# A change to a kernel

A Trainium2 kernel in raw Bass for eight cores. Each change is traced through the code before it is run; then its result is given, and at the end why.

## The inputs

From the reference program:

~~~python
D_MODEL = 1024
BATCH = 2
SEQ = 16384
DEPTH = 1
MEM_LEN = 256
POOL_WIDTH = D_MODEL // 2
POOL_WINDOWS = (2, 4, 8, 16)
POOL_GROUPS = len(POOL_WINDOWS)
POOL_GROUP_WIDTH = POOL_WIDTH // POOL_GROUPS
DIFF_HEADS = 4
DIFF_HEAD_DIM = 64
DIFF_V_DIM = 2 * DIFF_HEAD_DIM
Q_WIDTH = DIFF_HEADS * 2 * DIFF_HEAD_DIM
ATTN_WIDTH = DIFF_HEADS * DIFF_V_DIM
MIX_WIDTH = POOL_WIDTH + ATTN_WIDTH
IN_PROJ_WIDTH = POOL_WIDTH + 2 * Q_WIDTH + ATTN_WIDTH + MIX_WIDTH
Q_BLOCK = 128
ROPE_THETA = 10000.0
CROSS_HEADS = 4
CROSS_HEAD_DIM = D_MODEL // CROSS_HEADS
D_FF = 4 * D_MODEL
NORM_EPS = 1e-6
NEG_BIG = -1e30
def setup_inputs(seed: int = 0) -> dict:
    key = jax.random.key(seed)
    ks = jax.random.split(key, 24)
    f32 = jnp.float32
    def nrm(k, shape, scale):
        return jax.random.normal(k, shape, f32) * scale
    def gain(k, shape):
        return 1.0 + 0.02 * jax.random.normal(k, shape, f32)
    L = DEPTH
    return {
        "x": jax.random.normal(ks[0], (BATCH, SEQ, D_MODEL), f32),
        "mem": jax.random.normal(ks[1], (BATCH, MEM_LEN, D_MODEL), f32),
        "g_mix": gain(ks[2], (L, D_MODEL)),
        "w_in": nrm(ks[3], (L, D_MODEL, IN_PROJ_WIDTH), D_MODEL ** -0.5),
        "w_pool": nrm(ks[4], (L, POOL_GROUPS, POOL_GROUP_WIDTH, POOL_GROUP_WIDTH), POOL_GROUP_WIDTH ** -0.5),
        "pool_scale": gain(ks[5], (L, POOL_WIDTH)),
        "lambda_q1": nrm(ks[6], (L, DIFF_HEAD_DIM), 0.1),
        "lambda_k1": nrm(ks[7], (L, DIFF_HEAD_DIM), 0.1),
        "lambda_q2": nrm(ks[8], (L, DIFF_HEAD_DIM), 0.1),
        "lambda_k2": nrm(ks[9], (L, DIFF_HEAD_DIM), 0.1),
        "g_subln": gain(ks[10], (L, DIFF_V_DIM)),
        "w_out": nrm(ks[11], (L, MIX_WIDTH, D_MODEL), MIX_WIDTH ** -0.5),
        "g_cross": gain(ks[12], (L, D_MODEL)),
        "g_mem": gain(ks[13], (L, D_MODEL)),
        "w_cq": nrm(ks[14], (L, D_MODEL, D_MODEL), D_MODEL ** -0.5),
        "w_ckv": nrm(ks[15], (L, D_MODEL, 2 * D_MODEL), D_MODEL ** -0.5),
        "w_co": nrm(ks[16], (L, D_MODEL, D_MODEL), D_MODEL ** -0.5),
        "g_mlp": gain(ks[17], (L, D_MODEL)),
        "w_up": nrm(ks[18], (L, D_MODEL, D_FF), D_MODEL ** -0.5),
        "w_down": nrm(ks[19], (L, D_FF, D_MODEL), D_FF ** -0.5),
        "g_final": gain(ks[20], (D_MODEL,)),
    }
~~~

## The kernel

This version passes the check below. Parts that the changes do not touch are left out, as marked.

~~~python
import math
import numpy as np
import concourse.bass as bass
import concourse.mybir as mybir
from concourse.bass_utils import run_bass_kernel_spmd
F32 = mybir.dt.float32
BF16 = mybir.dt.bfloat16
I32 = mybir.dt.int32
U8 = mybir.dt.uint8
ALU = mybir.AluOpType
AF = mybir.ActivationFunctionType
AX = mybir.AxisListType
D = 1024
CH = 512
NCORE = 8
CPB = 4
HALO = 16
MEM = 256
DFF = 4096
EPS = 1e-6
LAM_INIT = 0.8 - 0.6 * math.exp(0.0)
TWO_PI = 2.0 * math.pi
CW1 = 6.28125
CW2 = TWO_PI - CW1
PI_LO = 3.1415925
ESZ = {F32: 4, BF16: 2, I32: 4, U8: 1}
class Sig:
    def __init__(self, sem, by=1):
        self.sem, self.by, self.n, self.at, self.counted = sem, by, 0, {}, False
    def up(self, *key):
        self.n += self.by
        self.at[key] = self.n
        return self.by
    def v(self, *key):
        return self.at[key] if self.counted else 1
    def total(self):
        return max(self.at.values()) if self.counted else 1
class Dry:
    def then_inc(self, sem, by):
        return self
    def wait_ge(self, sem, value):
        return self
    def op(self, *args, **kw):
        return self
    matmul = transpose = activation = tensor_tensor = tensor_scalar = tensor_copy = op
    scalar_tensor_tensor = reciprocal = reduce_sum = memset = dma_start = op
def build(S):
    NCH = S // CH
    M = NCH // CPB
    NT = S // 128
    nc = bass.Bass("TRN2", target_bir_lowering=False)
    def din(name, shape):
        return nc.dram_tensor(name, list(shape), F32, kind="ExternalInput").ap()
# ... lines 54 to 56 left out
    NPOS = 2 * NCH + CH
# ... lines 58 to 79 left out
    out_d = nc.dram_tensor("out", [M * CH, D], F32, kind="ExternalOutput").ap()
    KTs = nc.dram_tensor("KTs", [4, 128, S], BF16, kind="Internal").ap()
    Vs = nc.dram_tensor("Vs", [4, 128, NT, 128], BF16, kind="Internal").ap()
    Lscr = nc.dram_tensor("Lscr", [4, CH], F32, kind="Internal").ap()
    Rscr = nc.dram_tensor("Rscr", [2, CH], F32, kind="Internal").ap()
# ... lines 85 to 97 left out
    CK, CV, QU, GS, OUT, CQ, CO, UP, DN = 0, 1, 2, 3, 4, 5, 6, 7, 11
# ... lines 99 to 104 left out
    wbf = [nc.dram_tensor("wbf_" + sd[0], [128, 8, 1024], BF16, kind="Internal").ap()
           for sd in slab_defs]
    SB_BYTES = 212800
    from contextlib import ExitStack
    with ExitStack() as es:
        big = es.enter_context(nc.sbuf_tensor("big", [128, SB_BYTES], U8))
        psum = es.enter_context(nc.psum_tensor("psum", [128, 4096], F32))
        sigs = []
        def sig(name, by=1):
            s = Sig(es.enter_context(nc.semaphore(name)), by)
            sigs.append(s)
            return s
        def ring(name, n, by=1):
            return [sig(name + str(k), by) for k in range(n)]
# ... lines 119 to 132 left out
        def ps(k):
            return psum[:, k * 512:(k + 1) * 512]
        def psb(k):
            return psum[:, k * 512:(k + 1) * 512].bitcast(BF16)
# ... lines 137 to 165 left out
        NSL = 2
# ... lines 167 to 206 left out
        NKV = 2
        ktb = [sb([128, 1024], BF16) for _ in range(NKV)]
        vtb = [sb([128, 8, 128], BF16) for _ in range(NKV)]
        NPT = 8
        ptb = [sb([128, 2, CH], BF16) for _ in range(NPT)]
        assert top[0] == stage_top + 24 * 1024
        Os = [sb([128, CH], F32) for _ in range(2)]
# ... lines 214 to 253 left out
        ld_qu = sig("ld_qu", 16)
        ld_pos = sig("ld_pos", 16)
        ld_q = sig("ld_q", 16)
        ld_slab = ring("ld_slab", NSL, 16)
        ld_kt = ring("ld_kt", NKV, 16)
        ld_vt = ring("ld_vt", NKV, 16)
        st_out = ring("st_out", 2, 16)
        v_const = sig("v_const")
        a_lam = sig("a_lam")
        a_st = sig("a_stats")
        v_st = sig("v_stats")
        a_prep = sig("a_prep")
        v_xn = sig("v_xn")
        p_tr = sig("p_tr")
        a_tr = sig("a_tr")
        v_tr = sig("v_tr")
        p_mem = sig("p_mem")
        a_mem = sig("a_mem")
        v_mem = sig("v_mem")
        v_wkv = sig("v_wkv")
        v_ang = sig("v_ang")
        a_sin = sig("a_sin")
        v_tab = sig("v_tab")
        p_k = sig("p_k")
        v_rope = sig("v_rope")
        g_rope = sig("g_rope")
        p_v = sig("p_v")
        a_v = sig("a_v")
        p_q = sig("p_q")
        p_u = sig("p_u")
        a_u = sig("a_u")
        v_u = sig("v_u")
        p_g = sig("p_g")
        a_g = sig("a_g")
        g_win = sig("g_win")
        v_z = sig("v_z")
        p_pool = sig("p_pool")
        v_pool = sig("v_pool")
        p_qk = sig("p_qk")
        a_exp = sig("a_exp")
        v_mask = sig("v_mask")
        p_pv = sig("p_pv")
        v_ev = sig("v_evac")
        st_L = sig("st_L", 16)
        ld_L = sig("ld_L", 16)
        v_rec = sig("v_recip")
        st_R = sig("st_R", 16)
        ld_R = sig("ld_R", 16)
        v_o = sig("v_o")
        g_sq = sig("g_osq")
        p_ss = sig("p_ss")
        a_rs = sig("a_rs")
        v_y = sig("v_y")
        p_res = sig("p_res")
        v_res = sig("v_res")
        p_cq = sig("p_cq")
        a_cq = sig("a_cq")
        v_cq = sig("v_cq")
        p_cs = sig("p_cs")
        a_cs = sig("a_cs")
        p_cl = sig("p_cl")
        a_cl = sig("a_cl")
        p_co = sig("p_co")
        v_co = sig("v_co")
        p_up = sig("p_up")
        a_up = sig("a_up")
        v_up = sig("v_up")
        p_dn = sig("p_dn")
        v_dn = sig("v_dn")
        a_fin = sig("a_fin")
        v_out = sig("v_out")
        GB = [3, 4, 5, 6]
        TRB = [7, 0]
        NB = [0, 1, 2, 3]
        FB = [1, 2]
        OB, LB, XB = (4, 5), 6, 7
        LAG = 2
        def s_of(i, hh, kt):
            return hh * n_kt(i) + kt
        def q0_of(i, kt):
            return max(0, (kt - 16 * (M - 1 - i)) // 4) * 128
        def n_kt(i):
            return 16 * (M - i)
        def kv0(i, hh):
            return sum(8 * (M - k) for k in range(i)) + hh * 2 * (M - i)
        def ssq_kt(i, hh):
            return 30 if hh == 2 and i + 1 < M else min(n_kt(i) - 2, 24)
        def last_of_slab(n):
            i, s = slab_seq[n]
            if s == CK or s == CV:
                return p_mem, (("k", 7), ("v", 3))[s]
            if s == GS:
                return p_g, (i, 7)
            if s == CQ:
                return p_cq, (i, 7)
            if s >= DN:
                return p_dn, (i, s - DN, 7)
            if s >= UP:
                return p_up, (i, 8 * (s - UP) + 7)
            return p_res, ("C" if s == OUT else "D", i, 7)
        def kv_last(n):
            i = next(k for k in range(M) if n < kv0(k + 1, 0))
            return i, 8 * (n - kv0(i, 0)) + 7
        def slab_load(h, i, s):
            n = slab_no[i, s]
            if i == 0:
                h.wait_ge(cv_w[s].sem, cv_w[s].total())
            if n >= NSL:
                done, key = last_of_slab(n - NSL)
                h.wait_ge(done.sem, done.v(*key))
            h.dma_start(out=slabs[n % NSL], in_=wbf[s]).then_inc(ld_slab[n % NSL].sem, ld_slab[n % NSL].up(n))
        def kv_load(h, n, hh, kb):
            if n >= NKV and n >= kv0(kv_last(n)[0], 0) + NKV:
                h.wait_ge(p_pv.sem, p_pv.v(*kv_last(n - NKV)))
            sl = n % NKV
            h.dma_start(out=ktb[sl], in_=KTs[hh, :, kb * 1024:(kb + 1) * 1024]).then_inc(
                ld_kt[sl].sem, ld_kt[sl].up(n))
            h.dma_start(out=vtb[sl], in_=Vs[hh, :, kb * 8:(kb + 1) * 8, :]).then_inc(
                ld_vt[sl].sem, ld_vt[sl].up(n))
        def load_xa(h, c):
            sl = c % 2
            if c >= 2:
                h.wait_ge(v_xn.sem, v_xn.v("A", c - 2, 3))
            h.dma_start(out=xa[sl], in_=xb[c * CH:(c + 1) * CH, :].rearrange(
                "(t p) d -> p t d", p=128)).then_inc(ld_xa[sl].sem, ld_xa[sl].up(c))
        def load_xB(h, i):
            sl = i % 2
            if i < 2:
                h.wait_ge(v_xn.sem, v_xn.v("A", NCH - 2 + i, 3))
            else:
                h.wait_ge(st_out[sl].sem, st_out[sl].v(i - 2))
            rows, halo = (ld_xB[sl], ld_xH) if i >= 1 else (ld_x0, ld_h0)
            h.dma_start(out=xB[sl], in_=xo[i].rearrange("(t p) d -> p t d", p=128)).then_inc(rows.sem, rows.up(i))
            if i >= 1:
                h.wait_ge(v_xn.sem, v_xn.v("B", i - 1, 4))
            h.dma_start(out=xH, in_=xh[i]).then_inc(halo.sem, halo.up(i))
        def q_store(h, j, n):
            h.wait_ge(g_rope.sem, g_rope.v("B", j, n))
            if j >= 1 and n == 0:
                h.wait_ge(p_pv.sem, p_pv.v(j - 1, 4 * n_kt(j - 1) - 1))
            for a in range(4):
                hh, r0 = 2 * (n // 2) + a // 2, 64 * (a % 2) + 32 * (n % 2)
                h.dma_start(out=qT[r0:r0 + 32, hh, :], in_=qP[n][32 * a:32 * a + 32, :]).then_inc(
                    ld_q.sem, ld_q.up(j, n, a))
        def sums_out(h, i, hh):
            h.wait_ge(v_ev.sem, v_ev.v(i, hh, 2))
            h.dma_start(out=Lscr, in_=Ls[0:128:32, :]).then_inc(st_L.sem, st_L.up(i, hh))
            h.wait_ge(st_L.sem, st_L.v(i, hh))
            h.dma_start(out=Lc, in_=Lscr.rearrange("r (p a) -> p r a", a=4)).then_inc(ld_L.sem, ld_L.up(i, hh))
        def recips_out(h, i, hh):
            h.wait_ge(v_rec.sem, v_rec.v(i, hh, "lam"))
            h.dma_start(out=Rscr.rearrange("r (p a) -> p r a", a=4), in_=Rc).then_inc(st_R.sem, st_R.up(i, hh))
        def recips_in(h, i, hh):
            h.wait_ge(st_R.sem, st_R.v(i, hh))
            if hh >= 1:
                h.wait_ge(v_o.sem, v_o.v(i, hh - 1, 1))
            h.dma_start(out=Rb, in_=Rscr[None, :, :].broadcast_to([128, 2, CH])).then_inc(ld_R.sem, ld_R.up(i, hh))
        def sp_prog(h):
# ... lines 412 to 422 left out
            for c in range(NCH):
# ... lines 424 to 437 left out
                for n in range(4):
                    h.wait_ge(g_rope.sem, g_rope.v("A", c, n))
                    for a in range(4):
                        hh, r0 = 2 * (n // 2) + a // 2, 64 * (a % 2) + 32 * (n % 2)
                        h.dma_start(out=KTs[hh, r0:r0 + 32, c * CH:(c + 1) * CH],
                                    in_=kst[sl][n][32 * a:32 * a + 32, :]).then_inc(st_k[sl].sem, st_k[sl].up(c, n, a))
                h.wait_ge(a_v.sem, a_v.v(c, 3))
# ... lines 445 to 453 left out
            h.wait_ge(v_z.sem, v_z.v(0, 3, 1))
            for kb in range(NKV):
                kv_load(h, kb, 0, kb)
            for i in range(M):
# ... lines 458 to 460 left out
                nb = 2 * (M - i)
                for b in range(NKV, 4 * nb):
                    hp, k = b // nb - 1, b % nb
                    kv_load(h, kv0(i, 0) + b, b // nb, k)
# ... lines 465 to 489 left out
                if i + 1 < M:
                    h.wait_ge(p_dn.sem, p_dn.v(i, 0, 7))
                    for kb in range(NKV):
                        kv_load(h, kv0(i + 1, 0) + kb, 0, kb)
                slab_load(h, i, DN + 2)
# ... lines 495 to 497 left out
        def group(h, out, pairs):
            n = len(pairs)
            for k, (l, r) in enumerate(pairs):
                ins = h.matmul(out, lhsT=l, rhs=r, start=(k == 0), stop=(k == n - 1))
            return ins
        def pe_prog(h):
            h.wait_ge(ld_id.sem, ld_id.total())
            def front(c, t):
                h.wait_ge(v_xn.sem, v_xn.v("A", c, t))
                if t >= 2:
                    h.wait_ge(a_tr.sem, a_tr.v("A", c, t - 2))
                elif c >= 1:
                    h.wait_ge(a_tr.sem, a_tr.v("A", c - 1, t + 2))
                for fc in range(8):
                    ins = h.transpose(out=psb(t % 2)[:, fc * 128:fc * 128 + 128],
                                      in_=xnA[t][:, fc * 128:(fc + 1) * 128], identity=ident)
                ins.then_inc(p_tr.sem, p_tr.up("A", c, t))
            def memory_tr(k):
                h.wait_ge(v_xn.sem, v_xn.v("M", 0, k))
                h.wait_ge(a_tr.sem, a_tr.v("A", NCH - 1, k + 2))
                for fc in range(8):
                    ins = h.transpose(out=psb(k)[:, fc * 128:fc * 128 + 128],
                                      in_=memxn[k][:, fc * 128:(fc + 1) * 128], identity=ident)
                ins.then_inc(p_tr.sem, p_tr.up("M", 0, k))
            for t in range(4):
                front(0, t)
# ... lines 524 to 576 left out
        def prep_pe(h, j, t):
            P = 128 if t < 4 else 4 * HALO
            h.wait_ge(v_xn.sem, v_xn.v("B", j, t))
            if t >= 1:
                h.wait_ge(v_tr.sem, v_tr.v("B", j, t - 1))
            for fc in range(8):
                ins = h.transpose(out=psb(XB)[:, fc * 128:fc * 128 + P],
                                  in_=xnB[t % 4][0:P, fc * 128:(fc + 1) * 128], identity=ident[0:P, 0:P])
            ins.then_inc(p_tr.sem, p_tr.up("B", j, t))
        def q_pe(h, j, m):
            if m == 1:
                h.wait_ge(v_rope.sem, v_rope.v("B", j, 0))
            for n in (2 * m, 2 * m + 1):
                q1_pe(h, j, n)
        def q1_pe(h, j, n):
            group(h, ps(FB[n % 2]), [(wqu[:, kc, n * 128:(n + 1) * 128], hTN[:, kc, :]) for kc in range(8)]).then_inc(
                p_q.sem, p_q.up(j, n))
        def gates_pe(h, j):
            w = slab_wait(h, j, GS)
            for gc in range(8):
                if gc >= 4:
                    h.wait_ge(a_g.sem, a_g.v(j, gc - 4))
                group(h, ps(NB[gc % 4]), [(w[:, kc, gc * 128:(gc + 1) * 128], hTN[:, kc, :]) for kc in range(8)]).then_inc(
                    p_g.sem, p_g.up(j, gc))
        def u_pe(h, j):
            for g in range(4):
                if g >= 2:
                    h.wait_ge(a_u.sem, a_u.v(j, g - 2))
                    h.wait_ge(v_u.sem, v_u.v(j, g - 2))
                else:
                    h.wait_ge(a_g.sem, a_g.v(j, 5 + 2 * g))
                group(h, ps(NB[2 * (g % 2)]),
                      [(wqu[:, kc, 512 + g * 128:512 + (g + 1) * 128], hTN[:, kc, :]) for kc in range(8)])
                group(h, ps(NB[2 * (g % 2) + 1])[:, 0:4 * HALO],
                      [(wqu[:, kc, 512 + g * 128:512 + (g + 1) * 128], hTh[:, kc, :]) for kc in range(8)]).then_inc(
                    p_u.sem, p_u.up(j, g))
        def tr_pe(h, key, i, t, xn, P):
            h.wait_ge(v_xn.sem, v_xn.v(key, i, t))
            for fc in range(8):
                ins = h.transpose(out=psb(TRB[t % 2])[:, fc * 128:fc * 128 + P],
                                  in_=xn[0:P, fc * 128:(fc + 1) * 128], identity=ident[0:P, 0:P])
            ins.then_inc(p_tr.sem, p_tr.up(key, i, t))
        def resid_pe(h, key, i, srcT, w, m):
            for n in range(8):
                t, hf = n // 2, n % 2
                if n >= 4:
                    h.wait_ge(v_res.sem, v_res.v(key, i, n - 4))
                group(h, ps(GB[n % 4]), [(srcT[:, kc, t * 128:(t + 1) * 128], w[:, kc, hf * 512:(hf + 1) * 512])
                                         for kc in range(8)]).then_inc(p_res.sem, p_res.up(key, i, n))
                if n == 3 or n == 5:
                    tr_pe(h, key, i, t - 1, xnB[t - 1], 128)
            if i + 1 < M:
                if m == 1:
                    h.wait_ge(v_rope.sem, v_rope.v("B", i + 1, 0))
                q1_pe(h, i + 1, 2 * m)
            h.wait_ge(a_tr.sem, a_tr.v(key, i, 0))
            tr_pe(h, key, i, 2, xnB[2], 128)
            if i + 1 < M:
                q1_pe(h, i + 1, 2 * m + 1)
            h.wait_ge(v_tr.sem, v_tr.v(key, i, 1))
            tr_pe(h, key, i, 3, xnB[3], 128)
        def slab_wait(h, i, s):
            n = slab_no[i, s]
            h.wait_ge(ld_slab[n % NSL].sem, ld_slab[n % NSL].v(n))
            return slabs[n % NSL]
        def unit_pe(h, i):
            gT = gTs[i % 2]
            NK = n_kt(i)
            def qk(hh, kt):
                n, k8, sl = kv0(i, hh) + kt // 8, kt % 8, s_of(i, hh, kt) % 2
                q0 = q0_of(i, kt)
                if k8 == 0:
                    h.wait_ge(ld_kt[n % NKV].sem, ld_kt[n % NKV].v(n))
                if kt == 0 and hh == 0:
                    h.wait_ge(ld_q.sem, ld_q.v(i, 3, 3))
                if s_of(i, hh, kt) >= 2:
                    h.wait_ge(a_exp.sem, a_exp.v(i, s_of(i, hh, kt) - 2))
                elif i >= 1:
                    h.wait_ge(v_dn.sem, v_dn.v(i - 1, 2 * kt + 1))
                else:
                    h.wait_ge(a_u.sem, a_u.v(0, 2 + kt))
                    h.wait_ge(v_u.sem, v_u.v(0, 2 + kt))
                for cpt in range(2):
                    ins = h.matmul(ps(2 * sl + cpt)[:, q0:512],
                                   lhsT=ktb[n % NKV][64 * cpt:64 * (cpt + 1), k8 * 128:(k8 + 1) * 128],
                                   rhs=qT[64 * cpt:64 * (cpt + 1), hh, q0:512], start=True, stop=True,
                                   tile_position=(64 * cpt, 0))
                ins.then_inc(p_qk.sem, p_qk.up(i, s_of(i, hh, kt)))
            def pv(hh, kt):
                n, k8, s_ = kv0(i, hh) + kt // 8, kt % 8, s_of(i, hh, kt)
                q0 = q0_of(i, kt)
                if k8 == 0:
                    h.wait_ge(ld_vt[n % NKV].sem, ld_vt[n % NKV].v(n))
                if kt >= NK - 16:
                    h.wait_ge(v_mask.sem, v_mask.v(i, hh, kt))
                else:
                    h.wait_ge(a_exp.sem, a_exp.v(i, s_))
                for cpt in range(2):
                    if kt == 0 and hh >= 1:
                        h.wait_ge(v_ev.sem, v_ev.v(i, hh - 1, cpt))
                    elif kt == 0 and i >= 1:
                        h.wait_ge(v_dn.sem, v_dn.v(i - 1, OB[cpt]))
                    elif kt == 0:
                        h.wait_ge(v_mem.sem, v_mem.v(3))
                    ins = h.matmul(ps(OB[cpt])[:, q0:512], lhsT=vtb[n % NKV][:, k8, :],
                                   rhs=ptb[s_ % NPT][:, cpt, q0:512], start=(kt == 0), stop=(kt == NK - 1))
                if kt % 4 == 3:
                    if kt == 3 and hh >= 1:
                        h.wait_ge(v_ev.sem, v_ev.v(i, hh - 1, 2))
                    elif kt == 3 and i >= 1:
                        h.wait_ge(v_dn.sem, v_dn.v(i - 1, LB))
                    for pr in range(2):
                        for qd in range(4):
                            ins = h.matmul(ps(LB)[32 * qd:32 * qd + 32, q0:512], lhsT=ones[:, 0:32],
                                           rhs=ptb[(s_ - 3 + 2 * pr + qd // 2) % NPT][:, qd % 2, q0:512],
                                           start=(kt == 3 and pr == 0), stop=(kt == NK - 1 and pr == 1),
                                           tile_position=(0, 32 * qd), skip_group_check=True)
                ins.then_inc(p_pv.sem, p_pv.up(i, s_))
            def ssq(hp):
                h.wait_ge(g_sq.sem, g_sq.v(i, hp))
                if hp == 0:
                    h.wait_ge(v_pool.sem, v_pool.v(i, 3))
                else:
                    h.wait_ge(a_rs.sem, a_rs.v(i, hp - 1, 0))
                if hp == 1 and i + 1 < M:
                    h.wait_ge(v_tr.sem, v_tr.v("B", i + 1, 4))
                h.matmul(ps(XB), lhsT=ones32, rhs=osq, start=True, stop=True).then_inc(p_ss.sem, p_ss.up(i, hp))
            def pool_out(g):
                h.wait_ge(v_z.sem, v_z.v(i, g, 1))
                if g >= 1:
                    h.wait_ge(v_pool.sem, v_pool.v(i, g - 1))
                elif i >= 1:
                    h.wait_ge(v_dn.sem, v_dn.v(i - 1, XB))
                h.matmul(ps(XB), lhsT=wpool[:, g, :], rhs=zT[:, g, :], start=True, stop=True).then_inc(
                    p_pool.sem, p_pool.up(i, g))
            steps = [(hh, kt) for hh in range(4) for kt in range(NK)]
            for s_, (hh, kt) in enumerate(steps):
                qk(hh, kt)
                if hh == 0 and 8 <= kt < 12:
                    if kt == 8:
                        h.wait_ge(ld_wp.sem, ld_wp.total())
                    pool_out(kt - 8)
                if hh == 2 and i + 1 < M and 3 <= kt <= 11 and (kt - 3) % 2 == 0:
                    if kt == 3:
                        h.wait_ge(a_rs.sem, a_rs.v(i, 0, 0))
                    prep_pe(h, i + 1, (kt - 3) // 2)
                if hh >= 1 and kt == ssq_kt(i, hh):
                    ssq(hh - 1)
                if s_ >= LAG:
                    pv(*steps[s_ - LAG])
            for s_ in range(len(steps) - LAG, len(steps)):
                pv(*steps[s_])
            if i + 1 < M:
                for b in range(2):
                    h.wait_ge(a_exp.sem, a_exp.v(i, 4 * NK - 2 + b))
                gates_pe(h, i + 1)
            ssq(3)
            if i + 1 < M:
                u_pe(h, i + 1)
            h.wait_ge(v_y.sem, v_y.v(i, 3))
            h.wait_ge(a_exp.sem, a_exp.v(i, 4 * NK - 1))
            if i + 1 < M:
                h.wait_ge(v_u.sem, v_u.v(i + 1, 3))
                h.wait_ge(a_u.sem, a_u.v(i + 1, 3))
            w = slab_wait(h, i, OUT)
            resid_pe(h, "C", i, gT, w, 0)
            w = slab_wait(h, i, CQ)
            h.wait_ge(a_tr.sem, a_tr.v("C", i, 2))
            h.wait_ge(v_tr.sem, v_tr.v("C", i, 3))
            for oc in range(8):
                if oc >= 4:
                    if oc % 2 == 0:
                        h.wait_ge(a_cq.sem, a_cq.v(i, oc - 4))
                    else:
                        h.wait_ge(v_cq.sem, v_cq.v(i, oc - 4))
                group(h, ps(GB[oc % 4]), [(w[:, kc, oc * 128:(oc + 1) * 128], hTB[:, kc, :])
                                          for kc in range(8)]).then_inc(p_cq.sem, p_cq.up(i, oc))
            def scores(hh):
                if hh < 2:
                    h.wait_ge(a_cq.sem, a_cq.v(i, 4 + 2 * hh))
                    h.wait_ge(v_cq.sem, v_cq.v(i, 5 + 2 * hh))
                else:
                    h.wait_ge(a_cs.sem, a_cs.v(i, hh - 2))
                for mt in range(2):
                    ins = group(h, ps(3 + 2 * (hh % 2) + mt),
                                [(KcT[:, 2 * hh + dc, mt * 128:(mt + 1) * 128], qcT[:, 2 * hh + dc, :])
                                 for dc in range(2)])
                ins.then_inc(p_cs.sem, p_cs.up(i, hh))
            def outputs(hh):
                pc = pcT[hh % 2]
                h.wait_ge(a_cs.sem, a_cs.v(i, hh))
                if hh >= 1:
                    h.wait_ge(a_cl.sem, a_cl.v(i, hh - 1, 0))
                group(h, ps(7), [(ones, pc[:, mt, :]) for mt in range(2)]).then_inc(p_cl.sem, p_cl.up(i, hh))
# ... lines 771 to 795 left out
            for sd in range(4):
                w = slab_wait(h, i, DN + sd)
                h.wait_ge(v_up.sem, v_up.v(i, 8 * sd + 7))
                for n in range(8):
# ... lines 800 to 802 left out
                    if sd == 0 and 3 <= n < 7:
                        h.wait_ge(v_up.sem, v_up.v(i, 25 + n))
                    for k8 in range(8):
                        kc = sd * 8 + k8
                        ins = h.matmul(ps(n), lhsT=aT[:, kc, t * 128:(t + 1) * 128],
                                       rhs=w[:, k8, hf * 512:(hf + 1) * 512], start=(kc == 0), stop=(kc == 31))
                    ins.then_inc(p_dn.sem, p_dn.up(i, sd, n))
        def stats_act(h, key, i, t, xt, P, junk):
            h.activation(out=junk[0:P, :], in_=xt, func=AF.Square, accum_out=ssn[0:P, 2 * t:2 * t + 1]).then_inc(
                a_st.sem, a_st.up(key, i, t, 0))
            h.wait_ge(a_st.sem, a_st.v(key, i, t, 0))
            h.activation(out=lnv[0:P, 2 * t:2 * t + 2], in_=ssn[0:P, 2 * t:2 * t + 2], func=AF.Ln,
                         bias=epsc[0:P, 0:1], scale=1.0 / D).then_inc(a_st.sem, a_st.up(key, i, t, 1))
            h.wait_ge(a_st.sem, a_st.v(key, i, t, 1))
            h.activation(out=rstd[0:P, 2 * t:2 * t + 2], in_=lnv[0:P, 2 * t:2 * t + 2], func=AF.Exp,
                         scale=-0.5).then_inc(a_st.sem, a_st.up(key, i, t, 2))
        def tr_act(h, key, i, t, dst, P, gofs):
            h.wait_ge(p_tr.sem, p_tr.v(key, i, t))
            for fc in range(8):
                ins = h.activation(out=dst(fc), in_=psb(TRB[t % 2])[:, fc * 128:fc * 128 + P], func=AF.Copy,
                                   scale=gcols[:, gofs + fc:gofs + fc + 1])
            ins.then_inc(a_tr.sem, a_tr.up(key, i, t))
        def hTB_at(t):
            return lambda fc: hTB[:, fc, t * 128:(t + 1) * 128]
        def act_prog(h):
            def angles():
                h.wait_ge(v_const.sem, v_const.v("sums"))
                h.activation(out=lamw[:, 2:4], in_=lamw[:, 0:2], func=AF.Exp).then_inc(a_lam.sem, a_lam.up())
                h.wait_ge(v_ang.sem, v_ang.v("sin"))
                h.activation(out=sinb, in_=angy[:, 0:2 * NCH], func=AF.Sin)
                h.activation(out=sinr, in_=angy[:, 2 * NCH:NPOS], func=AF.Sin)
                h.activation(out=cosb, in_=turn[:, 0:2 * NCH], func=AF.Sin, scale=-1.0, bias=halfpi[:, 0:1])
                h.activation(out=cosr, in_=turn[:, 2 * NCH:NPOS], func=AF.Sin, scale=-1.0,
                             bias=halfpi[:, 0:1]).then_inc(a_sin.sem, a_sin.up())
            def square(c, t):
                if t == 0:
                    h.wait_ge(ld_xa[c % 2].sem, ld_xa[c % 2].v(c))
                    if c == 0:
                        h.wait_ge(v_const.sem, v_const.v("eps"))
                if c >= 1 or t >= 2:
                    h.wait_ge(a_st.sem, a_st.v("A", c, t - 2) if t >= 2 else a_st.v("A", c - 1, t + 2))
                h.activation(out=junksA[t % 2], in_=xa[c % 2][:, t, :], func=AF.Square,
                             accum_out=ssn[:, t:t + 1]).then_inc(a_st.sem, a_st.up("A", c, t))
            def rows(c):
                h.wait_ge(a_st.sem, a_st.v("A", c, 3))
                h.activation(out=lnv[:, 0:4], in_=ssn[:, 0:4], func=AF.Ln, bias=epsc[:, 0:1], scale=1.0 / D).then_inc(
                    a_st.sem, a_st.up("A", c, "ln"))
                h.wait_ge(a_st.sem, a_st.v("A", c, "ln"))
                if c >= 1:
                    h.wait_ge(v_xn.sem, v_xn.v("A", c - 1, 3))
                h.activation(out=rstd[:, 0:4], in_=lnv[:, 0:4], func=AF.Exp, scale=-0.5).then_inc(
                    a_st.sem, a_st.up("A", c, "rs"))
            def transposed(c, t):
                h.wait_ge(p_tr.sem, p_tr.v("A", c, t))
                if c >= 2 and t == 0:
                    h.wait_ge(p_v.sem, p_v.v(c - 2, 3))
                h.activation(out=hTA[c % 2][:, :, t * 128:(t + 1) * 128],
                             in_=psb(t % 2)[:, :].rearrange("p (a b) -> p a b", a=8), func=AF.Copy).then_inc(
                    a_tr.sem, a_tr.up("A", c, t))
            def values(c):
                if c >= 2:
                    h.wait_ge(st_v[c % 2].sem, st_v[c % 2].v(c - 2, 3))
                for t in range(4):
                    h.wait_ge(p_v.sem, p_v.v(c, t))
                    h.activation(out=vst[c % 2][:, :, t, :], in_=ps(6 + t % 2).rearrange("p (a b) -> p a b", a=4),
                                 func=AF.Copy).then_inc(a_v.sem, a_v.up(c, t))
            def memory_stats():
                h.wait_ge(ld_mem.sem, ld_mem.total())
                h.wait_ge(a_st.sem, a_st.v("A", NCH - 1, 3))
                for k in range(2):
                    stats_act(h, "M", 0, 4 + k, memx[:, k, :], 128, junksA[k])
            def memory_transposed():
                h.wait_ge(p_tr.sem, p_tr.v("M", 0, 0))
                for fc in range(8):
                    ins = h.activation(out=memT[:, fc, 0:128], in_=psb(0)[:, fc * 128:fc * 128 + 128], func=AF.Copy,
                                       scale=gcols[:, 24 + fc:25 + fc])
                ins.then_inc(a_tr.sem, a_tr.up("M", 0, 0))
            for t in range(4):
                square(0, t)
# ... lines 882 to 888 left out
            for c in range(NCH):
# ... lines 890 to 896 left out
                elif c + 2 == NCH:
                    memory_stats()
                else:
                    memory_transposed()
                values(c)
# ... lines 902 to 910 left out
        def prep_act(h, j):
            h.wait_ge(v_st.sem, v_st.v("B", j, 4))
            h.activation(out=lnP[:, 0:5], in_=ssP[:, 0:5], func=AF.Ln, bias=epsc[:, 0:1], scale=1.0 / D).then_inc(
                a_prep.sem, a_prep.up(j, 0))
            h.wait_ge(a_prep.sem, a_prep.v(j, 0))
            h.activation(out=rsP[:, 0:5], in_=lnP[:, 0:5], func=AF.Exp, scale=-0.5).then_inc(
                a_prep.sem, a_prep.up(j, 1))
        def gates_act(h, j):
            for gc in range(8):
                h.wait_ge(p_g.sem, p_g.v(j, gc))
                h.activation(out=gTs[j % 2][:, gc, :], in_=ps(NB[gc % 4]), func=AF.Sigmoid).then_inc(
                    a_g.sem, a_g.up(j, gc))
        def u_act(h, j):
            for g in range(4):
                h.wait_ge(p_u.sem, p_u.v(j, g))
                h.activation(out=uT[g][:, :, HALO:W2], in_=ps(NB[2 * (g % 2)]).rearrange("p (t c) -> p t c", t=4),
                             func=AF.Copy).then_inc(a_u.sem, a_u.up(j, g))
        def final_act(h, i):
            h.wait_ge(v_st.sem, v_st.v("F", i, 3))
            h.activation(out=lnF, in_=ssF, func=AF.Ln, bias=epsc[:, 0:1], scale=1.0 / D).then_inc(
                a_fin.sem, a_fin.up(i, "ln"))
            h.wait_ge(a_fin.sem, a_fin.v(i, "ln"))
            h.activation(out=rsF, in_=lnF, func=AF.Exp, scale=-0.5).then_inc(a_fin.sem, a_fin.up(i, "rs"))
        def resid_act(h, key, i, x, gofs):
            for t in range(4):
                h.wait_ge(v_res.sem, v_res.v(key, i, 2 * t + 1))
                stats_act(h, key, i, t, x[:, t, :], 128, junkP)
                if t >= 1 and (t - 1) % 2 == 0:
                    tr_act(h, key, i, t - 1, hTB_at(t - 1), 128, gofs)
        def unit_act(h, i):
            x = xB[i % 2]
            NK = n_kt(i)
            def rstd_o(hp):
                h.wait_ge(p_ss.sem, p_ss.v(i, hp))
                h.activation(out=rsl, in_=ps(XB), func=AF.Ln, bias=epsc[:, 0:1], scale=1.0 / 128).then_inc(
                    a_rs.sem, a_rs.up(i, hp, 0))
                h.wait_ge(a_rs.sem, a_rs.v(i, hp, 0))
                if hp >= 1:
                    h.wait_ge(v_y.sem, v_y.v(i, hp - 1))
                h.activation(out=rs, in_=rsl, func=AF.Exp, scale=-0.5).then_inc(a_rs.sem, a_rs.up(i, hp, 1))
            for hh in range(4):
                for kt in range(NK):
                    s_, q0 = s_of(i, hh, kt), q0_of(i, kt)
                    if hh >= 1 and kt == min(NK - 1, ssq_kt(i, hh) + 2):
                        rstd_o(hh - 1)
                    if hh == 0 and kt == 8 and i >= 1:
                        final_act(h, i - 1)
                    if hh == 2 and kt == 0 and i + 1 < M:
                        prep_act(h, i + 1)
                    if s_ >= NPT:
                        h.wait_ge(p_pv.sem, p_pv.v(i, (s_ - NPT) | 3))
                    h.wait_ge(p_qk.sem, p_qk.v(i, s_))
                    h.activation(out=ptb[s_ % NPT][:, :, q0:512],
                                 in_=psum[:, 1024 * (s_ % 2):1024 * (s_ % 2) + 1024].rearrange(
                                     "p (c q) -> p c q", c=2)[:, :, q0:512],
                                 func=AF.Exp, scale=0.125).then_inc(a_exp.sem, a_exp.up(i, s_))
            if i + 1 < M:
                gates_act(h, i + 1)
# ... lines 969 to 977 left out
            def cross_exp(hh):
                h.wait_ge(p_cs.sem, p_cs.v(i, hh))
                if hh >= 2:
                    h.wait_ge(p_co.sem, p_co.v(i, hh - 2, 1))
                b0 = 512 * (3 + 2 * (hh % 2))
                h.activation(out=pcT[hh % 2], in_=psum[:, b0:b0 + 1024].rearrange("p (m q) -> p m q", m=2),
                             func=AF.Exp, scale=1.0 / 16.0).then_inc(a_cs.sem, a_cs.up(i, hh))
# ... lines 985 to 1007 left out
        def angles_dve(h):
# ... lines 1009 to 1022 left out
            h.wait_ge(v_ang.sem, v_ang.v(4))
            h.tensor_scalar(out=angy, in0=ang, scalar1=PI_LO, scalar2=-PI_LO, op0=ALU.min, op1=ALU.max).then_inc(
                v_ang.sem, v_ang.up(5))
            h.wait_ge(v_ang.sem, v_ang.v(5))
            h.scalar_tensor_tensor(out=turn, in0=angy, scalar=-1.0, in1=angy, op0=ALU.mult, op1=ALU.max).then_inc(
                v_ang.sem, v_ang.up("sin"))
            for g in (3, 2, 1, 0):
# ... lines 1030 to 1034 left out
        def rotate_dve(h, key, c, b, cos, sin, n, t0, t1):
            h.tensor_scalar(out=t0, in0=sinr[:, 0:n], scalar1=sinb[:, b:b + 1], scalar2=None, op0=ALU.mult)
            h.tensor_scalar(out=t1, in0=cosr[:, 0:n], scalar1=sinb[:, b:b + 1], scalar2=None, op0=ALU.mult).then_inc(
                v_tab.sem, v_tab.up(key, c, b, 0))
            h.wait_ge(v_tab.sem, v_tab.v(key, c, b, 0))
            h.scalar_tensor_tensor(out=cos, in0=cosr[:, 0:n], scalar=cosb[:, b:b + 1], in1=t0, op0=ALU.mult,
                                   op1=ALU.subtract)
            h.scalar_tensor_tensor(out=sin, in0=sinr[:, 0:n], scalar=cosb[:, b:b + 1], in1=t1, op0=ALU.mult,
                                   op1=ALU.add).then_inc(v_tab.sem, v_tab.up(key, c, b, 1))
        def xn_dve(h, key, i, t, xn, xt, P, col):
            h.wait_ge(a_st.sem, a_st.v(key, i, col, 2))
            h.tensor_scalar(out=xn[0:P, :], in0=xt, scalar1=rstd[0:P, 2 * col:2 * col + 1], scalar2=None,
                            op0=ALU.mult).then_inc(v_xn.sem, v_xn.up(key, i, t))
        def own_rows(j, t):
            return (xB[j % 2][:, t, :], 128) if t < 4 else (xH, 4 * HALO)
        def squares(t):
            return hTN[:, 2 * (t % 4):2 * (t % 4) + 2, :].rearrange("p a b -> p (a b)")
# ... lines 1052 to 1066 left out
        def prep_xn(h, j, t):
            xt, P = own_rows(j, t)
            h.wait_ge(a_prep.sem, a_prep.v(j, 1))
            if t == 4:
                h.wait_ge(p_tr.sem, p_tr.v("B", j, 0))
            elif j == 0:
                h.wait_ge(p_tr.sem, p_tr.v("A", NCH - 1, t))
            h.tensor_scalar(out=xnB[t % 4][0:P, :], in0=xt, scalar1=rsP[0:P, t:t + 1], scalar2=None,
                            op0=ALU.mult).then_inc(v_xn.sem, v_xn.up("B", j, t))
        def prep_tr(h, j, t):
            h.wait_ge(p_tr.sem, p_tr.v("B", j, t))
            for fc in range(8):
                if t < 4:
                    out, P = hTN[:, fc, t * 128:(t + 1) * 128], 128
                else:
                    out, P = hTh[:, fc, :], 4 * HALO
                ins = h.tensor_scalar(out=out, in0=psb(XB)[:, fc * 128:fc * 128 + P], scalar1=gcols[:, fc:fc + 1],
                                      scalar2=None, op0=ALU.mult)
            ins.then_inc(v_tr.sem, v_tr.up("B", j, t))
        def tables_dve(h, j):
            for t in range(4):
                c0, b = 128 * t, NCH + 4 * j + t
                if t >= 1:
                    h.wait_ge(v_tab.sem, v_tab.v("B", j, b - 1, 1))
                rotate_dve(h, "B", j, b, cosB[:, c0:c0 + 128], sinB[:, c0:c0 + 128], 128, tabB_t[0], tabB_t[1])
        def q_dve(h, j, m):
            if m == 0:
                h.wait_ge(v_tab.sem, v_tab.v("B", j, NCH + 4 * j + 3, 1))
            h.wait_ge(p_q.sem, p_q.v(j, 2 * m + 1))
            if m == 1:
                h.wait_ge(g_rope.sem, g_rope.v("B", j, 1))
            rope_dve(h, "B", j, m, ps(FB[0]), ps(FB[1]), cosB, sinB, tmpB)
        def u_dve(h, j, g):
            h.wait_ge(p_u.sem, p_u.v(j, g))
            h.tensor_copy(out=uT[g][:, :, 0:HALO], in_=ps(NB[2 * (g % 2) + 1])[:, 0:4 * HALO].rearrange(
                "p (t c) -> p t c", t=4)).then_inc(v_u.sem, v_u.up(j, g))
        def z_dve(h, j, g):
# ... lines 1104 to 1106 left out
            h.scalar_tensor_tensor(out=z4, in0=nxt[:, :, HALO:W2], scalar=1.0 / (2 << g), in1=uT[g][:, :, HALO:W2],
                                   op0=ALU.mult, op1=ALU.subtract).then_inc(v_z.sem, v_z.up(j, g, 0 if j + 1 == M else 1))
            if j + 1 == M:
                h.wait_ge(v_z.sem, v_z.v(j, g, 0))
# ... lines 1111 to 1115 left out
        def final_stats(h, i, t):
            if i >= 1 and t == 0:
                h.wait_ge(a_fin.sem, a_fin.v(i - 1, "ln"))
            h.wait_ge(v_dn.sem, v_dn.v(i, 2 * t + 1))
            xt = xB[i % 2][:, t, :]
            h.scalar_tensor_tensor(out=squares(t), in0=xt, scalar=1.0, in1=xt, op0=ALU.mult, op1=ALU.mult,
                                   accum_out=ssF[:, t:t + 1]).then_inc(v_st.sem, v_st.up("F", i, t))
        def final_out(h, i, t):
            if t == 0:
                h.wait_ge(a_fin.sem, a_fin.v(i, "rs"))
            xt = xB[i % 2][:, t, :]
            h.scalar_tensor_tensor(out=xt, in0=xt, scalar=rsF[:, t:t + 1], in1=gfin, op0=ALU.mult,
                                   op1=ALU.mult).then_inc(v_out.sem, v_out.up(i, t))
        def tr_dve(h, key, i, t, gofs):
            h.wait_ge(p_tr.sem, p_tr.v(key, i, t))
            for fc in range(8):
                ins = h.tensor_scalar(out=hTB[:, fc, t * 128:(t + 1) * 128],
                                      in0=psb(TRB[t % 2])[:, fc * 128:fc * 128 + 128],
                                      scalar1=gcols[:, gofs + fc:gofs + fc + 1], scalar2=None, op0=ALU.mult)
            ins.then_inc(v_tr.sem, v_tr.up(key, i, t))
        def rope_dve(h, key, i, m, half0, half1, cos, sin, tmp):
            h.tensor_tensor(out=tmp[0], in0=half0, in1=cos, op=ALU.mult)
            h.tensor_tensor(out=tmp[2], in0=half0, in1=sin, op=ALU.mult)
            h.tensor_tensor(out=tmp[1], in0=half1, in1=sin, op=ALU.mult)
            h.tensor_tensor(out=tmp[3], in0=half1, in1=cos, op=ALU.mult).then_inc(v_rope.sem, v_rope.up(key, i, m))
        def dve_prog(h):
            def front(c):
                for t in range(4):
                    h.wait_ge(a_st.sem, a_st.v("A", c, "rs"))
                    if c >= 1:
                        h.wait_ge(p_tr.sem, p_tr.v("A", c - 1, t))
                    h.tensor_scalar(out=xnA[t], in0=xa[c % 2][:, t, :], scalar1=rstd[:, t:t + 1], scalar2=None,
                                    op0=ALU.mult).then_inc(v_xn.sem, v_xn.up("A", c, t))
# ... lines 1149 to 1162 left out
                v_const.sem, v_const.up("sums"))
# ... lines 1164 to 1194 left out
            for fc in range(8):
                ins = h.tensor_scalar(out=memT[:, fc, 128:256], in0=psb(1)[:, fc * 128:fc * 128 + 128],
                                      scalar1=gcols[:, 24 + fc:25 + fc], scalar2=None, op0=ALU.mult)
            ins.then_inc(v_tr.sem, v_tr.up("M", 0, 1))
            for t in range(5):
                prep_stats(h, 0, t)
# ... lines 1201 to 1236 left out
        def unit_dve(h, i):
            x = xB[i % 2]
            gT = gTs[i % 2]
            NK = n_kt(i)
            def evac(hp):
                h.wait_ge(p_pv.sem, p_pv.v(i, s_of(i, hp, NK - 1)))
                if hp == 3:
                    evac_sums(hp)
                for cpt in range(2):
                    h.tensor_copy(out=Os[cpt], in_=ps(OB[cpt])).then_inc(v_ev.sem, v_ev.up(i, hp, cpt))
                if hp < 3:
                    evac_sums(hp)
            def evac_sums(hp):
                if hp >= 1:
                    h.wait_ge(st_L.sem, st_L.v(i, hp - 1))
                h.tensor_copy(out=Ls, in_=ps(LB)).then_inc(v_ev.sem, v_ev.up(i, hp, 2))
            def recip(hp):
                h.wait_ge(ld_L.sem, ld_L.v(i, hp))
                h.tensor_tensor(out=Lc[:, 0:2, :], in0=Lc[:, 0:2, :], in1=Lc[:, 2:4, :], op=ALU.add).then_inc(
                    v_rec.sem, v_rec.up(i, hp, "sum"))
                h.wait_ge(v_rec.sem, v_rec.v(i, hp, "sum"))
                if hp >= 1:
                    h.wait_ge(st_R.sem, st_R.v(i, hp - 1))
                h.reciprocal(out=Rc, in_=Lc[:, 0:2, :]).then_inc(v_rec.sem, v_rec.up(i, hp, "rec"))
                h.wait_ge(v_rec.sem, v_rec.v(i, hp, "rec"))
                h.tensor_scalar(out=Rc[:, 1, :], in0=Rc[:, 1, :], scalar1=neglam[:, 0:1], scalar2=None,
                                op0=ALU.mult).then_inc(v_rec.sem, v_rec.up(i, hp, "lam"))
            def combine(hp):
                h.wait_ge(ld_R.sem, ld_R.v(i, hp))
                for cpt in range(2):
                    h.tensor_tensor(out=Os[cpt], in0=Os[cpt], in1=Rb[:, cpt, :], op=ALU.mult).then_inc(
                        v_o.sem, v_o.up(i, hp, cpt))
                h.wait_ge(v_o.sem, v_o.v(i, hp, 1))
                if hp >= 1:
                    h.wait_ge(v_y.sem, v_y.v(i, hp - 1))
                h.tensor_tensor(out=oo, in0=Os[0], in1=Os[1], op=ALU.add).then_inc(v_o.sem, v_o.up(i, hp, 2))
            def gate(hp):
                h.wait_ge(a_rs.sem, a_rs.v(i, hp, 1))
                h.scalar_tensor_tensor(out=oo, in0=oo, scalar=gsub[:, 0:1], in1=rs, op0=ALU.mult,
                                       op1=ALU.mult).then_inc(v_o.sem, v_o.up(i, hp, 3))
                h.wait_ge(v_o.sem, v_o.v(i, hp, 3))
                h.tensor_tensor(out=gT[:, 4 + hp, :], in0=oo, in1=gT[:, 4 + hp, :], op=ALU.mult).then_inc(
                    v_y.sem, v_y.up(i, hp))
            def pool_out(g):
                h.wait_ge(p_pool.sem, p_pool.v(i, g))
                h.scalar_tensor_tensor(out=gT[:, g, :], in0=ps(XB), scalar=pscale[:, g:g + 1], in1=gT[:, g, :],
                                       op0=ALU.mult, op1=ALU.mult).then_inc(v_pool.sem, v_pool.up(i, g))
# ... lines 1284 to 1287 left out
            for hh in range(4):
                for kt in range(NK):
# ... lines 1290 to 1309 left out
                    if kt >= NK - 16:
                        h.wait_ge(a_exp.sem, a_exp.v(i, s_))
                        p = ptb[s_ % NPT][:, :, q0:q0 + 128]
                        h.tensor_tensor(out=p, in0=p, in1=masks[:, kt % 4:kt % 4 + 1, :].broadcast_to([128, 2, 128]),
                                        op=ALU.mult).then_inc(v_mask.sem, v_mask.up(i, hh, kt))
                if hh >= 1:
                    gate(hh - 1)
# ... lines 1317 to 1358 left out
        def win_last(g):
            return g % 2
        def pool_prog(h):
# ... lines 1362 to 1365 left out
            def convert(s):
                for (src, r0, c0, n_, d0) in slab_defs[s][1]:
                    h.dma_start(out=wbf[s][:, :, d0:d0 + n_],
                                in_=src[r0:r0 + 1024, c0:c0 + n_].rearrange("(k p) c -> p k c", p=128)).then_inc(
                        cv_w[s].sem, cv_w[s].up())
            order = list(range(UP + 2))
# ... lines 1372 to 1384 left out
            def q_pool(j, m):
                t0, t1, t2, t3 = tmpB
                h.wait_ge(v_rope.sem, v_rope.v("B", j, m))
                h.tensor_tensor(out=qP[2 * m], in0=t0, in1=t1, op=ALU.subtract).then_inc(
                    g_rope.sem, g_rope.up("B", j, 2 * m))
                h.tensor_tensor(out=qP[2 * m + 1], in0=t2, in1=t3, op=ALU.add).then_inc(
                    g_rope.sem, g_rope.up("B", j, 2 * m + 1))
# ... lines 1392 to 1406 left out
            def store_out(i):
                h.wait_ge(v_out.sem, v_out.v(i, 3))
                h.dma_start(out=out_d[i * CH:(i + 1) * CH, :].rearrange("(t p) d -> p t d", p=128),
                            in_=xB[i % 2]).then_inc(st_out[i % 2].sem, st_out[i % 2].up(i))
# ... lines 1411 to 1440 left out
            def _(h):
                pe_prog(h)
            @block.scalar
            def _(h):
                act_prog(h)
            @block.vector
            def _(h):
                dve_prog(h)
            @block.gpsimd
            def _(h):
                pool_prog(h)
            @block.sync
            def _(h):
                sp_prog(h)
    return nc
def own_row(M, m, t, j):
    return 2048 * (M - 1 - m) + 512 * t + 128 * j
def make_in_maps(S, x, mem, g_mix, w_in, w_pool, pool_scale, lambda_q1, lambda_k1, lambda_q2, lambda_k2,
                 g_subln, w_out, g_cross, g_mem, w_cq, w_ckv, w_co, g_mlp, w_up, w_down, g_final):
    f = lambda a: np.ascontiguousarray(np.asarray(a, dtype=np.float32))
    NCH = S // CH
    M = NCH // CPB
# ... lines 1463 to 1506 left out
_NC_CACHE = {}
def run(S, inputs):
    key = S
    if key not in _NC_CACHE:
        _NC_CACHE[key] = build(S)
    nc = _NC_CACHE[key]
    in_maps = make_in_maps(S, **inputs)
    res = run_bass_kernel_spmd(nc, in_maps, core_ids=list(range(NCORE)))
    return res
def assemble(S, results, key="out"):
    NCH = S // CH
    M = NCH // CPB
    out = np.zeros((2, S, D), np.float32)
    for c in range(NCORE):
        b, j = c // CPB, c % CPB
        o = np.asarray(results[c][key]).reshape(M, CH, D)
        for m in range(M):
            for t in range(4):
                t0 = own_row(M, m, t, j)
                out[b, t0:t0 + 128] = o[m, 128 * t:128 * (t + 1)]
    return out
def kernel(**inputs):
    S = int(np.asarray(inputs["x"]).shape[1])
    res = run(S, inputs)
    return assemble(S, res.results)
~~~

## The check

Each version is built for the chip and then run in the instruction-level simulator with its race detector on. The run must end, and the outputs must be finite and agree with the reference within bounds. A version can fail by a data race, a semaphore race, a deadlock, NaN or inf, wrong values, a read of memory that it has not written, or a refusal by the build. The simulator fills memory that was never written with NaN and refuses most reads of bytes that still belong to an earlier tile.

## Change 1, to the kernel above

~~~diff
--- before.py
+++ after.py
@@ -327,7 +327,7 @@
         NB = [0, 1, 2, 3]
         FB = [1, 2]
         OB, LB, XB = (4, 5), 6, 7
-        LAG = 2
+        LAG = 3
         def s_of(i, hh, kt):
             return hh * n_kt(i) + kt
         def q0_of(i, kt):
@@ -662,15 +662,16 @@
                                    rhs=qT[64 * cpt:64 * (cpt + 1), hh, q0:512], start=True, stop=True,
                                    tile_position=(64 * cpt, 0))
                 ins.then_inc(p_qk.sem, p_qk.up(i, s_of(i, hh, kt)))
-            def pv(hh, kt):
+            def pv(hh, kt, part):
                 n, k8, s_ = kv0(i, hh) + kt // 8, kt % 8, s_of(i, hh, kt)
                 q0 = q0_of(i, kt)
-                if k8 == 0:
-                    h.wait_ge(ld_vt[n % NKV].sem, ld_vt[n % NKV].v(n))
-                if kt >= NK - 16:
-                    h.wait_ge(v_mask.sem, v_mask.v(i, hh, kt))
-                else:
-                    h.wait_ge(a_exp.sem, a_exp.v(i, s_))
+                if part != 1:
+                    if k8 == 0:
+                        h.wait_ge(ld_vt[n % NKV].sem, ld_vt[n % NKV].v(n))
+                    if kt >= NK - 16:
+                        h.wait_ge(v_mask.sem, v_mask.v(i, hh, kt))
+                    else:
+                        h.wait_ge(a_exp.sem, a_exp.v(i, s_))
                 for cpt in range(2):
                     if kt == 0 and hh >= 1:
                         h.wait_ge(v_ev.sem, v_ev.v(i, hh - 1, cpt))
@@ -678,8 +679,18 @@
                         h.wait_ge(v_dn.sem, v_dn.v(i - 1, OB[cpt]))
                     elif kt == 0:
                         h.wait_ge(v_mem.sem, v_mem.v(3))
-                    ins = h.matmul(ps(OB[cpt])[:, q0:512], lhsT=vtb[n % NKV][:, k8, :],
-                                   rhs=ptb[s_ % NPT][:, cpt, q0:512], start=(kt == 0), stop=(kt == NK - 1))
+                    if part == 2:
+                        ins = h.matmul(ps(OB[cpt])[:, q0:512], lhsT=vtb[n % NKV][:, k8, :],
+                                       rhs=ptb[s_ % NPT][:, cpt, q0:512], start=(kt == 0), stop=(kt == NK - 1),
+                                       skip_group_check=True)
+                    else:
+                        r0, m = 64 * cpt, (cpt + part + s_) % 2
+                        ins = h.matmul(ps(OB[m])[:, q0:512], lhsT=vtb[n % NKV][r0:r0 + 64, k8, :],
+                                       rhs=ptb[s_ % NPT][r0:r0 + 64, m, q0:512], start=False,
+                                       stop=(kt == NK - 1 and part == 1), tile_position=(r0, 0),
+                                       skip_group_check=True)
+                if part == 0:
+                    return
                 if kt % 4 == 3:
                     if kt == 3 and hh >= 1:
                         h.wait_ge(v_ev.sem, v_ev.v(i, hh - 1, 2))
@@ -711,6 +722,9 @@
                     p_pool.sem, p_pool.up(i, g))
             steps = [(hh, kt) for hh in range(4) for kt in range(NK)]
             for s_, (hh, kt) in enumerate(steps):
+                hp, kp = steps[max(s_ - LAG, 0)]
+                if s_ >= LAG and kp >= 1:
+                    pv(hp, kp, 0)
                 qk(hh, kt)
                 if hh == 0 and 8 <= kt < 12:
                     if kt == 8:
@@ -723,9 +737,9 @@
                 if hh >= 1 and kt == ssq_kt(i, hh):
                     ssq(hh - 1)
                 if s_ >= LAG:
-                    pv(*steps[s_ - LAG])
+                    pv(hp, kp, 1 if kp >= 1 else 2)
             for s_ in range(len(steps) - LAG, len(steps)):
-                pv(*steps[s_])
+                pv(*steps[s_], 2)
             if i + 1 < M:
                 for b in range(2):
                     h.wait_ge(a_exp.sem, a_exp.v(i, 4 * NK - 2 + b))
~~~

### Trace

1. The diff, in order.
 - `LAG = 2` becomes 3: the distance in steps from `qk` to `pv`. It touches `ptb`, `ktb`, `vtb` lifetimes and the time of `p_pv`.
 - `pv(hh, kt, part)`: the waits on `ld_vt`, `v_mask`, `a_exp` move under `part != 1`.
 - The PV matmul: part 2 is the old full-row form. Parts 0 and 1 use 64-row tiles at rows 0 and 64, into `OB` banks 4 and 5, with `start=False`.
 - `if part == 0: return`: no increment and no sums matmul.
 - Main loop: `pv(hp, kp, 0)` before `qk`, then part 1 or 2 after the extras.
 - Tail: the last three steps use part 2.

2. Is every product covered once? For even s_, part 0 has cpt 0: r0=0, m=(0+0+s_)%2=0, bank 4; cpt 1: r0=64, m=1, bank 5. Part 1 has r0=0, m=1, bank 5; r0=64, m=0, bank 4. For odd s_ the banks swap. Each of the two outputs receives rows 0-63 and 64-127 once, with `ptb` indexed by the same m as the bank. `vtb` and `ptb` slices begin at the same partition, 0 or 64, which agrees with `tile_position=(r0, 0)`; the output covers all 128 partitions. The shape is that of `qk`: 64 rows by 128 columns. The sum is complete.

3. Are the written-bits set before a `start=False` matmul? `kp >= 1` selects parts 0 and 1, so kt=0 always takes part 2 with `start=True`. `q0_of(i, 0)` is `max(0, negative or 0)*128` = 0, so all 512 columns of both banks are written on 128 partitions. The Trainium skill's PSUM page says a matmul without the first flag adds where the bit is set. At kt=15, M-1-i=0, q0=384, and columns 384-511 are added to; earlier columns stay. The sums bank 6 keeps its own `start`. Closed by `1 if kp >= 1 else 2`.

4. Loop trips. s_=0,1,2: no pv; `steps[max(s_ - LAG, 0)]` is (0,0), and kp=0 blocks part 0. s_=3: qk(3), then pv(0,2). s_=4: pv0(1), qk(4), pv1(1). s_=10: pv0(7), qk(10), pool_out(2), pv1(7) with the sums matmuls. For NK=16, s_=18: pv0(15), qk(head 1, kt 2), pv1(15). s_=19: kp=0 of head 1, part 2. The last, s_=63: pv0(60), qk(63), pv1(60), then tail 61, 62, 63 in part 2. Every step is done once, and `p_pv` rises in ascending order, one per step. The stop flag falls on part 1 for head ends 0 to 2 and on part 2 for the last.

5. Part 1 drops its waits. Part 0 of the same step passed them earlier on the same queue, and those sems only rise. `v_ev` and `v_dn` waits belong to kt=0, still in part 2; the kt=3 sums wait sits after `if part == 0: return`. Nothing is lost.

6. Does `p_pv` on the last matmul of part 1 cover part 0 and cpt 0? TensorE matmuls complete in program order by the Trainium skill's TensorE page, which calls one increment on the last tile sound. So `evac`, the `ptb` reuse and `kv_load` see finished work.

7. Ring lifetimes with a larger lag. exp s_=12 waits p_pv(7), raised in step 10 after qk(10), which needs exp(8); exp(8) needs p_pv(3), raised in step 6. Generally exp s_ needs at most p_pv(s_-5), while extras in step s_ follow p_pv(s_-4). The sums at s_ read `ptb` s_-3..s_, guarded by `(s_ - NPT) | 3`. No cycle. For `vtb`, block n-2's last tile is signalled at step 8(n-1)+2, ahead of qk at 8n.

8. Head borders. p_pv of a head's last tile now comes after qk(next, 2), formerly after qk(next, 1). qk(next, 2) needs exp(next, 0), which is new. What can hold that exp? At head 2, kt 0, ACT first runs `prep_act`, waiting for `v_st.v("B", j, 4)`. If DVE issued those squares after `evac(1)`, there would be a cycle: evac(1) needs p_pv of head 1, that needs qk(2,2), that needs the exp behind `prep_act`. The call sites in `unit_dve` are left out; nothing printed puts the squares behind evac(1), so no fault rests on it. The other ACT waits are at kt 8 or near the ssq steps. `prep_pe` first stands at kt=3 of head 2, after p_pv at kt=2, so evac is not blocked there.

9. ssq: at NK=16 it stands after qk(14), before pv1(11). exp up to 14 needs p_pv(7), raised in step 10. At kt=30 (NK≥32), exp 30 needs p_pv(23), raised in step 26. `rstd_o` at kt 15 waits p_ss from step 14. No loop.

10. Row tiles into one bank: the Trainium skill says different row tiles may not access one bank at the same time and that software must keep them apart. For even s_: pv0 r0→4, r64→5; qk r0→bank 2sl, r64→2sl+1; pv1 r0→5, r64→4. The risky pair is pv0 r64→5 and pv1 r0→5. Between them, row strip 0 must run its qk matmul, at least 128 columns, and matmuls start in order, so qk r0 cannot start before pv0 r64 has started. The two halves of pv0 have equal N and the skill gives starts about 4 ns apart, so pv0 r64 ends about 4 ns after pv0 r0, well inside qk r0's 53 ns or more.
 Does the margin hold on every timing? N of pv0 may exceed qk's by 128 columns on the diagonal, so a pv0 r64 held back by its weights could eat the margin. No semaphore excludes that; it is a narrow remainder.

11. Across steps: pv1(s_) has r0→(1+s_)%2, and pv0(s_+1) has r0→(s_+1)%2, the same bank; r64 likewise. So the neighbouring parts keep strip and bank together; the `+ s_` in `m` closes it. Full-row matmuls (kt 0, sums, tail) share strips with both tiles and queue behind them. qk banks 0-3 are disjoint from 4, 5 and 6.

12. Readers of banks 4 and 5: `evac` waits p_pv(last); the next write is pv(next, 0, 2), which waits `v_ev` for each cpt. No write falls between.

13. Weighing. Coverage, bits, increments and ring reuse close. The riskiest new access is pv1's row-0 write into the bank that pv0's row-64 tile just wrote; qk's matmul pair between the two and in-order matmul issue separate them. A bank conflict flagged by the detector is the main way to fail, ahead of a cycle through unseen DVE placement. The forecast is a pass.

Verdict before the run: it passes the check (chance of passing: 68 in 100).

### Result

The version failed with a data race.

~~~text
PsumBankConflict: PSUM bank conflict (core 0): PE WRITE(psum) and the earlier PE WRITE(psum) both use PSUM bank 4, partitions 0-31, and nothing orders them: the earlier instruction is PE instruction #3396 and engine PE is only synchronized with PE instructions through #3390. PSUM collision: two Tensor Engine matmuls from different row tiles (stationary operands at SBUF partitions 64 and 0, tiling mode 64x128) write the same PSUM bank quadrant (partitions 0-127 and 0-127) without ordering. The PE array runs different row tiles of one tiling mode concurrently; on trn2 this is NRT error 1004 (PSUM_COLLISION) at 4 or more fp32 columns per matmul and silently wrong sums at 1-2 columns.
Prior Instruction I-4036 :  PE Matmult out=[dt.float32@psum_set+2048:[[4096, 128], [1, 512]]] in=[dt.bfloat16@big_set+6895712:[[106400, 64], [1, 512]], dt.bfloat16@big_set+6892768:[[106400, 64], [1, 128]]] start_tensor_calc=False stop_tensor_calc=False tile_size=(64, 128) tile_position=(64, 0) 
Current Instruction I-4040 :  PE Matmult out=[dt.float32@psum_set+2048:[[4096, 128], [1, 512]]] in=[dt.bfloat16@big_set+86112:[[106400, 64], [1, 512]], dt.bfloat16@big_set+83168:[[106400, 64], [1, 128]]] start_tensor_calc=False stop_tensor_calc=False tile_size=(64, 128) tile_position=(0, 0) 
~~~

## Trying a fix

Step 10 left this open: no semaphore orders `pv` part 1 after part 0. I-4036 is part 0 at row 64, I-4040 is part 1 at row 0, both bank 4 (offset 2048), for an odd `s_`. Part 1 needs a wait on part 0's completion; `qk` may stay between them.

~~~diff
--- before.py
+++ after.py
@@ -294,4 +294,5 @@
         v_mask = sig("v_mask")
         p_pv = sig("p_pv")
+        p_half = sig("p_half")
         v_ev = sig("v_evac")
         st_L = sig("st_L", 16)
@@ -673,4 +674,6 @@
                     else:
                         h.wait_ge(a_exp.sem, a_exp.v(i, s_))
+                else:
+                    h.wait_ge(p_half.sem, p_half.v(i, s_))
                 for cpt in range(2):
                     if kt == 0 and hh >= 1:
@@ -691,4 +694,5 @@
                                        skip_group_check=True)
                 if part == 0:
+                    ins.then_inc(p_half.sem, p_half.up(i, s_))
                     return
                 if kt % 4 == 3:
~~~

The wait orders part 1 behind its own part 0 and, since matmuls complete in order, behind every earlier step's tiles; across the steps of one head each strip keeps its bank, and at a head border the `v_ev` waits at kt=0 follow `p_pv` of the last step. The increment is earlier on the same queue, so the wait adds no cycle. One more semaphore is needed, and the left-out declarations hide the total. The larger lag could still meet an unseen DVE placement, such as the squares behind `evac(1)`. A pass is the likelier outcome. Chance of passing: 82 in 100.

The patched version passed the check.

The run confirms that the wait on `p_half` orders `pv` part 1 behind part 0 and that no other fault follows; the patched version was not run on a chip. The patch cures the fault with real order. It gives up only the freedom of part 1 to start before part 0 completes; `qk` still stands between them. The left-out placement of the squares, which the forecast guessed at, blocked nothing.

## Why change 1 failed

The deciding rule is stated by the Trainium skill's PSUM page: different row tiles may not access one PSUM bank at once, and software must order them. Before the change, PV used all 128 rows in one tile, and `qk` kept each row tile in its own bank through `2 * sl + cpt`, so queue order was enough.

On a chip, overlapping writes would raise error 1004 or corrupt sums. Whether these overlap, with `qk` using both strips between them, is not run and not settled.

The trace in hindsight. Step 10 went wrong. It named the right pair, "pv0 r64→5 and pv1 r0→5" (its even-step form), and quoted the rule. It then set the pair aside as a narrow remainder, on start order and an estimate of "about 4 ns" against "53 ns or more", even while writing "No semaphore excludes that". An estimated distance was taken for ordering. The check demands that something order the accesses, and the printed code between `pv(hp, kp, 0)` and `pv(hp, kp, 1 if kp >= 1 else 2)` has no wait that part 0 satisfies; part 0 increments nothing before `return`. That was visible before the run.

Step 10 also followed only one of two crossed pairs: pv0 rows 0-63 and pv1 rows 64-127 share the other bank.

Step 13 repeated the error. The possible cycle in step 8 was left open; the patched version keeps that order and passes.

To carry over. When matmuls are placed in row tiles, list for each PSUM bank and 32-partition quadrant the successive writers by row strip. Where the writer changes from one row tile to a different row tile of the same tiling mode, look for an explicit drain or a semaphore wait, before the later write, from which the completion of the earlier matmul or of a matmul issued after it follows, directly or through another engine; the check does not accept intervening matmuls or queue order in its place.
